# A change to a kernel

A Trainium2 kernel in raw Bass. Each change is traced through the code before it is run; then its result is given, and at the end why.

## The inputs

From the reference program:

~~~python
D_MODEL = 1024
BATCH = 1
SEQ = 512
DEPTH = 2
DEC_BATCH = 8
DEC_SEQ = 1
PAST_LEN = 512
PAGE_SIZE = 128
M_HEADS = 4
M_HEAD_DIM = 128
G_HEADS = 4
G_KEY_DIM = 64
G_VAL_DIM = 128
G_GATE_RANK = 16
G_GATE_TAU = 16.0
A_HEADS = 8
A_QK_DIM = 64
A_V_DIM = 128
CHUNK = 64
Q_BLOCK = 128
FFN_HIDDEN = 2816
CONV_WIDTH = 3
NORM_EPS = 1e-6
N_REC_LAYERS = (DEPTH + 1) // 2
N_ATT_LAYERS = DEPTH // 2
M_W = M_HEADS * M_HEAD_DIM
GK_W = G_HEADS * G_KEY_DIM
GV_W = G_HEADS * G_VAL_DIM
REC_IN_SIZES = (M_W, M_W, M_W, M_W, M_HEADS, M_HEADS, GK_W, GK_W, GV_W, GV_W, G_GATE_RANK)
REC_IN_W = sum(REC_IN_SIZES)
REC_OUT_W = M_W + GV_W
A_QK_W = A_HEADS * 2 * A_QK_DIM
A_V_W = A_HEADS * A_V_DIM
ATT_IN_W = 2 * A_QK_W + A_V_W
kernel_name = 'hybrid_mlstm_gla_diffattn_convffn_step'
~~~

The reference program's inputs, by name, type and shape:

~~~text
x_prompt: float32 [1, 512, 1024]
x_sample: float32 [8, 1, 1024]
state_mlstm_C: float32 [1, 8, 4, 128, 128]
state_mlstm_n: float32 [1, 8, 4, 128]
state_mlstm_m: float32 [1, 8, 4]
state_gla_S: float32 [1, 8, 4, 64, 128]
state_ffn_conv: float32 [2, 8, 2, 2816]
cache_k: float32 [1, 40, 128, 8, 128]
cache_v: float32 [1, 40, 128, 8, 128]
page_table: int32 [8, 4]
norm_mix_g: float32 [2, 1024]
norm_ffn_g: float32 [2, 1024]
rec_w_in: float32 [1, 1024, 3608]
rec_b_mgate: float32 [1, 8]
rec_w_gate_up: float32 [1, 16, 256]
rec_b_gate: float32 [1, 256]
rec_m_norm_g: float32 [1, 128]
rec_g_norm_g: float32 [1, 128]
rec_w_out: float32 [1, 1024, 1024]
att_w_in: float32 [1, 1024, 3072]
att_q_norm_g: float32 [1, 64]
att_k_norm_g: float32 [1, 64]
att_lambda_q1: float32 [1, 64]
att_lambda_k1: float32 [1, 64]
att_lambda_q2: float32 [1, 64]
att_lambda_k2: float32 [1, 64]
att_out_norm_g: float32 [1, 128]
att_w_out: float32 [1, 1024, 1024]
ffn_w_up: float32 [2, 1024, 2816]
ffn_w_gate: float32 [2, 1024, 2816]
ffn_conv_w: float32 [2, 3, 2816]
ffn_conv_b: float32 [2, 2816]
ffn_w_down: float32 [2, 2816, 1024]
~~~

## The kernel

This version passes the check below. Parts that the changes do not touch are left out, as marked.

~~~python
import math
from contextlib import ExitStack
import concourse.bass as bass
import numpy as np
from concourse import mybir
P = 128
D_MODEL, T, B = 1024, 512, 8
NT = T + B
HALF = NT // 2
KT = D_MODEL // P
M_HEADS, G_PAIRS, A_HEADS, A_QK = 4, 2, 8, 64
G_KEY = 64
# ... lines 13 to 17 left out
LC_M = 128
NC_M = T // LC_M
LC_G = 128
NC_G = T // LC_G
BLK, WIDE = 32, 64
# ... lines 23 to 26 left out
S_REC_IN = 29
# ... lines 28 to 33 left out
FIRST_SLABS = [28, 0, 4, 8, 12]
HEAD_SLABS = [[13, 1, 5, 9, 24, 25], [14, 2, 6, 10, 26, 27], [15, 3, 7, 11, 16, 17], [18, 19, 20, 21, 22, 23]]
REC_TILES = FIRST_SLABS + sum(HEAD_SLABS, [])
PER_HEAD = len(HEAD_SLABS[0])
# ... lines 38 to 43 left out
PARAMS = [("g_mix0", KT), ("g_ffn0", KT), ("g_mix1", KT), ("g_ffn1", KT),
# ... lines 45 to 58 left out
class Steps:
    def __init__(self, sem, names):
        self.sem, self.names = sem, names.split()
        self.n = len(self.names)
    def at(self, name, r=0):
        return r * self.n + self.names.index(name) + 1
    def all(self, r):
        return r * self.n
def build(nc, a):
    F32, F32R, I32 = mybir.dt.float32, mybir.dt.float32r, mybir.dt.int32
    ALU, ACT, AX = mybir.AluOpType, mybir.ActivationFunctionType, mybir.AxisListType
    V, S, G, TE = nc.vector, nc.scalar, nc.gpsimd, nc.tensor
    ds = bass.ds
    ctx = ExitStack()
    with ctx:
# ... lines 74 to 81 left out
        def sem(name):
            return ctx.enter_context(nc.semaphore(name))
# ... lines 84 to 101 left out
        sq = place("sq", [P, 2, NT], at=at)
        rstd = place("rstd", [P, NT], at=at)
# ... lines 104 to 134 left out
        kv = place("kv", [P, B, P], at=at)
        c_n = place("c_n", [P, 2 * P], at=at)
        w_s = place("w_s", [P, 3, B], at=at)
        nw = place("nw", [P, B], at=at)
        nq = place("nq", [P, B], at=at)
        v_ws = place("v_ws", [P, B], at=at)
        k_ws = place("k_ws", [P, B], at=at)
        den_s = place("den_s", [P, B], at=at)
        hnum_s = place("hnum_s", [P, B], at=at)
        e_negm = place("e_negm", [P, T], at=at)
# ... lines 145 to 147 left out
        h_head, den = sq[:, 1, :], rstd[:, 0:T]
# ... lines 149 to 181 left out
        ssum = ge[:, :]
# ... lines 183 to 228 left out
        ps = ctx.enter_context(nc.psum_tensor("ps", [P, 8, 512], F32))
        def p_(name, k=0, n=None):
# ... lines 231 to 236 stand in the diff
                if name in cols:
                    return t[:, cols[name][0]:cols[name][1]]
        def half(bank, h):
            return ps[:, bank + h, 0:HALF]
        def pair(bank):
            return ps[:, bank:bank + 2, 0:HALF]
        def two(ap):
            return ap.rearrange("p (a t) -> p a t", a=2)
        IDENT, ONES = c_("ident"), c_("ones")
# ... lines 246 to 249 left out
        drained = sem("drained")
# ... lines 251 to 260 left out
        squared, summed = sem("squared"), sem("summed")
        tile_free, x_hi, x_lo = sem("tile_free"), sem("x_hi"), sem("x_lo")
        n_row, n_high, n_low = sem("n_row"), sem("n_high"), sem("n_low")
        sP, sA = Steps(sem("sum_pe"), "sum"), Steps(sem("sum_act"), "lr rms")
        nA = Steps(sem("norm_act"), "lr rms hi0 hi1 hi2 hi3 hi4 hi5 hi6 hi7")
        nD = Steps(sem("norm_dve"), "n0 n1 lo0 n2 lo1 n3 lo2 n4 lo3 n5 lo4 n6 lo5 n7 lo6 lo7")
        nP = Steps(sem("norm_pe"), "sum")
        gtD = Steps(sem("gate_dve"), "f i neg lf b m lfm ms ri a nm r20 r21 r22 r23 s0 s1 s2 mo0")
        gtA = Steps(sem("gate_act"), "exp ln acol")
# ... lines 270 to 276 stand in the diff
        intra_in, inter_in, negm_in = sem("intra_in"), sem("inter_in"), sem("negm_in")
        rows_out, kb_in, qb_in = sem("rows_out"), sem("kb_in"), sem("qb_in")
# ... lines 279 to 287 left out
        gD = Steps(sem("gla_dve"), "n16 n8 n4 n2 n1 n0 s0 s1 s2 s3 kv ss")
        vP, vA, aS = Steps(sem("gla_v_pe"), "vt"), Steps(sem("gla_v_act"), "vt"), Steps(sem("gla_as_act"), "as")
        gG = Steps(sem("gla_pool"), "sa")
        v_rows_out, v_rows_in = ([sem(f"v_rows_{n}{i}") for i in range(G_PAIRS)] for n in ("out", "in"))
        early_free, early_done, late_done = sem("early_free"), sem("early_done"), sem("late_done")
# ... lines 293 to 300 left out
        aA = Steps(sem("att_act"), "sqq ex0 att0 ex1 sqk kr ex2 att1 ex3 att2 lrq rq vr att3 sqo se lrk rk lro ro vt orow")
# ... lines 302 to 310 left out
        bA = Steps(sem("first_act"), "sqs mask lrs rqs sqq turned kr sqk lrq rq lrk rk vr vt")
# ... lines 312 to 318 left out
        tA = Steps(sem("soft_act"), "ex sq lr rms hi")
        tG = Steps(sem("soft_pool"), "zero new0 new1")
        tD = Steps(sem("soft_dve"), "newc mt d1 d2 l1 l2 r v1 o1 o2 o3 c1 a mix lo")
# ... lines 322 to 325 left out
        def wait(eng, steps, name, r=0):
            eng.wait_ge(steps.sem, steps.at(name, r))
# ... lines 328 to 330 left out
        def _(sp):
# ... lines 332 to 338 left out
            def load_phase(name, groups):
                nk = dict((n, k) for n, _, k in PHASES)[name]
                first, end = groups
# ... lines 342 to 409 left out
        def _(pe):
            def multiply(name, hi, lo, i, s, bank, k_at, ks, first, last, ready=None, w_at=0, signal=True, free=None):
# ... lines 412 to 414 left out
                if is_a_wait(4 * i + (f + s - 3)):
                    pe.wait_ge(drained, 4 * i + (f + s - 3))
                for k in range(ks):
                    if ready is not None:
                        pe.wait_ge(*ready(w_at + k))
                    w = slice((w_at + k) * P, (w_at + k + 1) * P)
                    for h in range(2):
                        for w_part, m_part in ((w_hi, hi), (w_hi, lo), (w_lo, hi)):
                            start = first and k == 0 and w_part is w_hi and m_part is hi
                            stop = last and k == ks - 1 and w_part is w_lo
                            ins = TE.matmul(half(bank, h), w_part[:, buf, w],
                                            m_part[:, k_at + k, h * HALF:(h + 1) * HALF], start=start, stop=stop)
                    if free is not None and k < ks - 1:
                        ins.then_inc(free, 1)
                if signal:
                    ins.then_inc(slab_done, 1)
# ... lines 431 to 437 stand in the diff
                multiply(name, h_hi, h_lo, 0, 0, 0, KT - 1, 1, False, True, ready, w_at=KT - 1)
            def project(name, n, done=0, hi=h_hi, lo=h_lo, last_tiles=None, rooted=None):
                def group(i, slabs=4):
                    for s in range(slabs):
                        if not (isinstance(i, int) and 4 * i + s < done):
                            if rooted is not None and isinstance(i, int) and 4 * i + s == done + 1:
                                wait(pe, sA, "rms", rooted)
# ... lines 445 to 451 left out
                elif groups == 2:
# ... lines 453 to 460 left out
            def slab_part(n, buf, ks, bank, hi=h_hi, lo=h_lo):
                if ks[0] == 0:
                    pe.wait_ge(lo_split, n + 1)
                for k in ks:
                    w = slice(k * P, (k + 1) * P)
                    for g in range(2):
                        for w_part, m_part in ((w_hi, hi), (w_hi, lo), (w_lo, hi)):
                            ins = TE.matmul(half(bank, g), w_part[:, buf, w], m_part[:, k, g * HALF:(g + 1) * HALF],
                                            start=k == 0 and w_part is w_hi and m_part is hi,
                                            stop=k == KT - 1 and w_part is w_lo)
                if KT - 1 in ks:
# ... lines 472 to 483 stand in the diff
            for n in range(len(FIRST_SLABS)):
                if n == 4:
                    pe.wait_ge(drained, 3)
                    wait(pe, gtD, "a")
                    for c in range(NC_M):
# ... lines 489 to 492 left out
            def decay_up(p):
                for n in range(2):
                    ins = TE.matmul(half(6 * p, n), c_("w_gate_up")[64:80, p * P:(p + 1) * P],
                                    gates[64:80, n * HALF:(n + 1) * HALF], start=True, stop=True)
# ... lines 497 to 502 left out
            for h in range(M_HEADS):
                q, k, v = z[:, h, :], z[:, 4 + h, :], z[:, 8 + h, :]
                first = len(FIRST_SLABS) + PER_HEAD * h
# ... lines 506 to 530 stand in the diff
                    if c:
                        wait(pe, mD, f"cn{c - 1}", h)
                    TE.matmul(ps[:, 6, t], v_tok[:, c, :], e_mat[:, c, :], start=True, stop=c == 0)
                    ins = TE.matmul(ps[:, 7, t], ONES, e_mat[:, c, :], start=True, stop=c == 0) if c == 0 else None
                    if c:
                        TE.matmul(ps[:, 6, t], c_n[:, 0:P], q_w[:, t], start=False, stop=True)
                        TE.matmul(ps[:, 7, t], ONES, e_mat[:, c, :], start=True, stop=False)
                        ins = TE.matmul(ps[:, 7, t], c_n[:, P:2 * P], q_w[:, t], start=False, stop=True)
# ... lines 539 to 566 stand in the diff
                for t, (w_part, m_part) in enumerate(((w_hi, h_hi), (w_lo, h_hi), (w_hi, h_lo))):
                    if m == 0 and t == 2:
                        wait(pe, hD, "lo")
                    for k in range(KT // 2):
                        w = slice((m % 2 * 4 + k) * P, (m % 2 * 4 + k + 1) * P)
                        for g in range(2):
                            ins = TE.matmul(ps[:, bank + step * g, 0:HALF], w_part[:, n % 2, w],
                                            m_part[:, k, g * HALF:(g + 1) * HALF], start=t == 0 and k == 0,
                                            stop=t == 2 and k == KT // 2 - 1)
                ins.then_inc(slab_done if m % 2 else early_done, 1)
            def late(c, ks):
                n = F_OUT + S_OUT // 2 + c // 2
                if ks[0] == 0:
                    pe.wait_ge(lo_split, n + 1)
                    if c >= 4:
                        pe.wait_ge(drained, F_OUT + (1, 3, 3, 4)[c - 4])
                for k in ks:
                    w = slice((c % 2 * 4 + k) * P, (c % 2 * 4 + k + 1) * P)
                    for g in range(2):
                        for w_part, m_part in ((w_hi, h_hi), (w_hi, h_lo), (w_lo, h_hi)):
                            ins = TE.matmul(half(LATE_BANK[c], g), w_part[:, n % 2, w],
                                            m_part[:, 4 + k, g * HALF:(g + 1) * HALF],
                                            start=k == 0 and w_part is w_hi and m_part is h_hi,
# ... lines 590 to 611 left out
            wait(pe, vA, "vt")
            early(0, 0)
            pe.wait_ge(drained, S_REC_IN)
# ... lines 615 to 617 left out
            def within(p):
# ... lines 619 to 622 left out
                else:
                    wait(pe, mA, "rms", M_HEADS - 1)
# ... lines 625 to 649 left out
            def chunk_states(p):
                wait(pe, gA, "kdt", p)
                wait(pe, vA, "vt", p)
# ... lines 653 to 699 left out
            wait(pe, vA, "vt", 1)
# ... lines 701 to 725 left out
            pe.wait_ge(drained, FIRST["ffn0"] - 1)
# ... lines 727 to 742 left out
            pe.wait_ge(drained, FIRST["att_q"] + 5)
            pe.wait_ge(n_low, KT)
            slab_part(slab, slab % 2, range(KT // 2), 0, n_hi, n_lo)
            pe.wait_ge(drained, slab)
            wait(pe, lamD, "prod")
            TE.matmul(ps[:, 5, 0:2], ONES[0:64, :], lam[0:64, 0:2], start=True, stop=True).then_inc(lamP.sem, 1)
# ... lines 749 to 791 left out
            def head(h, u, first=False):
                n = FIRST["att_kv"] + 2 * (h + 1)
                bufs = (FIRST["att_kv"] % 2, (FIRST["att_kv"] + 1) % 2)
                def part(s, k0, k1):
                    slab_part(n + s, bufs[s], range(k0, k1), 0, n_hi, n_lo)
# ... lines 797 to 814 left out
                if first:
                    wait(pe, bA, "vt")
                else:
                    wait(pe, aA, "vt", h - 1)
# ... lines 819 to 858 left out
                TE.matmul(ps[:, 7, 0:16], ONES[0:16, :], s_dm[0:16, :], start=True, stop=True).then_inc(aP.sem, 1)
# ... lines 860 to 862 left out
                TE.matmul(ps[:, 4, :], ONES, sq3[:, 2, 0:T], start=True, stop=True).then_inc(aP.sem, 1)
# ... lines 864 to 867 left out
                TE.matmul(ps[:, 4, 0:16], ONES, s_sum[:, :], start=True, stop=True).then_inc(aP.sem, 1)
# ... lines 869 to 885 left out
            wait(pe, aA, "vt", H - 1)
# ... lines 887 to 902 left out
            TE.matmul(ps[:, 7, 0:16], ONES[0:16, :], s_dm[0:16, :], start=True, stop=True).then_inc(zP.sem, 1)
# ... lines 904 to 913 left out
            TE.matmul(ps[:, 3, 0:16], ONES, s_sum[:, :], start=True, stop=True).then_inc(zP.sem, 1)
            value_sums(1, 2, zP)
            wait(pe, tG, "new1")
            TE.matmul(ps[:, 1, 0:P], ONES, s_new[:, :], start=True, stop=True).then_inc(tP.sem, 1)
# ... lines 918 to 924 left out
            TE.matmul(ps[:, 4, :], ONES, sq3[:, 2, 0:T], start=True, stop=True).then_inc(zP.sem, 1)
# ... lines 926 to 932 left out
            wait(pe, tA, "sq")
            TE.matmul(ps[:, 7, 2 * P:2 * P + 64], ONES, s_r2[:, 0, :], start=True, stop=True).then_inc(tP.sem, 1)
# ... lines 935 to 941 left out
            pe.wait_ge(drained, FIRST["ffn1"] - 1)
# ... lines 943 to 945 left out
        def walk(eng, name, split, drain):
# ... lines 947 to 961 left out
            if loops > peeled:
                with eng.Fori(peeled, loops) as i:
# ... lines 964 to 968 left out
        def _(act):
            LN_EXP = "natural_log_exp_and_others"
            def rsqrt(out, total, n, steps, ln, r=0):
                S.activation(out, total, ACT.Ln, bias=eps[:, :], scale=1.0 / n).then_inc(steps.sem, 1)
                wait(act, steps, ln, r)
                return S.activation(out, out, ACT.Exp, scale=-0.5)
            def split(name, i, s, nk):
                n = FIRST[name] + s
                act.wait_ge(landed[n % RAW], 16 * (i + n // RAW + 1))
                if is_a_wait(4 * i + (n - 1)):
                    act.wait_ge(slab_done, 4 * i + (n - 1))
# ... lines 980 to 986 stand in the diff
                S.activation(h_hi[:, c, :], x[:, c, :], ACT.Copy, scale=p_(gain, c, 1)).then_inc(x_hi, 1)
            def out_squares(name, r, gain):
                def drain(i, s):
                    c = 4 * i + s
                    act.wait_ge(drained, FIRST[name] + c + 1)
# ... lines 992 to 994 left out
            def down_squares(name, r, gain):
                def drain(i, s):
                    if s % 2:
                        act.wait_ge(drained, 4 * i + (FIRST[name] + s + 1))
# ... lines 999 to 1001 left out
            def root(r, bank):
                wait(act, sP, "sum", r - 1)
                rsqrt(two(rstd[:, :]), pair(bank), D_MODEL, sA, "lr", r - 1).then_inc(sA.sem, 1)
            def norm(bank):
                wait(act, nP, "sum")
                wait(act, small, "eps")
                rsqrt(two(rstd[:, :]), pair(bank), D_MODEL, nA, "lr").then_inc(nA.sem, 1)
# ... lines 1009 to 1015 left out
                        act.wait_ge(n_row, c + 1)
                        S.copy(n_hi[:, c, :], hn[:, c % 2, :]).then_inc(n_high, 1)
# ... lines 1018 to 1024 stand in the diff
                else:
                    split("rec_out", 0, n + 2 - S_REC_IN, KT)
# ... lines 1027 to 1061 left out
            for n in range(2, len(FIRST_SLABS)):
                if n == 4:
                    wait(act, gtP, "acol")
                    S.copy(a_col[:, :, :], ps[:, 5, 0:4 * NC_M].rearrange("p (c h) -> p c h", h=4)).then_inc(gtA.sem, 1)
                rec_step(n)
            def size_of_decay(p):
                wait(act, lP, f"up{p}")
                S.activation(two(ln_t[:, p, :]), pair(6 * p), ACT.Abs, bias=p_("b_gate", p, 1)).then_inc(lA.sem, 1)
            def log_of_decay(p):
                wait(act, lA, f"abs{p}")
# ... lines 1072 to 1074 left out
            for h in range(M_HEADS):
                first = len(FIRST_SLABS) + PER_HEAD * h
                if h:
                    wait(act, mD, "rd", h - 1)
                else:
                    act.wait_ge(s_rows_in, 16)
                S.activation(w_s[:, :, :].rearrange("p a b -> p (a b)"), r_all[:, h, :], ACT.Exp).then_inc(mA.sem, 1)
                act.wait_ge(inter_in, 16 * (h + 1))
                S.activation(w_int[:, :], w_int[:, :], ACT.Exp).then_inc(mA.sem, 1)
                wait(act, mD, "em", h)
                for c in range(NC_M):
                    ins = S.activation(e_mat[:, c, :], e_mat[:, c, :], ACT.Exp, bias=a_col[:, c, h:h + 1])
                ins.then_inc(mA.sem, 1)
                rec_step(first)
                wait(act, mP, "ktr", h)
                S.copy(k_tok[:, :, :].rearrange("p c k -> p (c k)"), ps[:, 4, :]).then_inc(mA.sem, 1)
# ... lines 1091 to 1111 stand in the diff
                    S.copy(lev[:, len(LEVELS) + 1, :], z[:, 16, 0:T]).then_inc(dA.sem, 1)
                wait(act, mD, "hs2", h)
# ... lines 1114 to 1120 stand in the diff
            levels = lev[:, :, :].rearrange("p l t -> p (l t)")
            def same_time(p):
# ... lines 1123 to 1147 left out
            def values(p):
                wait(act, vP, "vt", p)
# ... lines 1150 to 1173 left out
            def sample_squares(p):
                wait(act, gP, "os", p)
                S.copy(g_os[:, :, :], ps[:, 5:7, 384:384 + B]).then_inc(gA.sem, 1)
                for hh in range(2):
                    S.activation(sq[:, hh, T:NT], ps[:, 5 + hh, 384:384 + B], ACT.Square, scale=Q_SCALE).then_inc(oA.sem, 1)
            def roots(p):
                for hh, bank in ((0, 3), (1, 5)):
                    wait(act, oP, f"ssq{hh}", p)
                    rsqrt(two(sq[:, hh, :]), pair(bank), P, oA, f"lr{hh}", p).then_inc(oA.sem, 1)
            def output_highs(p):
                for hh in range(2):
                    wait(act, oD, f"mix{hh}", p)
# ... lines 1186 to 1188 left out
            act.wait_ge(early_free, 1)
            wait(act, mD, "mix", M_HEADS - 1)
# ... lines 1191 to 1193 left out
            rec_step(S_REC_IN - 1)
# ... lines 1195 to 1203 left out
            squares(0)
            values(1)
            query_decays(1)
            sample_squares(0)
            split("rec_out", 0, 3, KT)
            far_decays(1)
            roots(0)
            output_highs(0)
            far_scores(1)
            near_scores(1)
            split("rec_out", 0, 4, KT)
            squares(1)
            sample_squares(1)
            roots(1)
            split("rec_out", 0, 5, KT)
            output_highs(1)
            def late_drain(c):
                act.wait_ge(drained, F_OUT + c + 1)
# ... lines 1222 to 1254 left out
            act.wait_ge(drained, F_KV)
# ... lines 1256 to 1260 left out
            rsqrt(qs_t[:, :, :].rearrange("p h b -> p (h b)"), ps[:, 6, 0:64], A_QK, bA, "lrs").then_inc(bA.sem, 1)
# ... lines 1262 to 1265 left out
            S.copy(two(kraw[:, :]), pair(0)).then_inc(bA.sem, 1)
            S.activation(two(sq3[:, 1, :]), pair(0), ACT.Square).then_inc(bA.sem, 1)
            wait(act, bP, "ssq")
            rsqrt(two(rs3[:, 0, :]), pair(2), A_QK, bA, "lrq").then_inc(bA.sem, 1)
            split("att_kv", 0, 2, KT)
            wait(act, bP, "ssk")
            rsqrt(two(rs3[:, 1, :]), pair(4), A_QK, bA, "lrk").then_inc(bA.sem, 1)
            act.wait_ge(slab_done, F_KV + 2)
            S.copy(two(vn[:, :]), pair(6)).then_inc(bA.sem, 1)
# ... lines 1275 to 1287 left out
            def head(h, u, i, h0):
# ... lines 1289 to 1303 left out
                S.activation(two(sq3[:, 1, :]), pair(0), ACT.Square).then_inc(aA.sem, 1)
                S.copy(two(kraw[:, :]), pair(0)).then_inc(aA.sem, 1)
# ... lines 1306 to 1311 left out
                rsqrt(two(rs3[:, 0, :]), pair(6), A_QK, aA, "lrq", h).then_inc(aA.sem, 1)
# ... lines 1313 to 1315 left out
                S.copy(two(vn[:, :]), pair(0)).then_inc(aA.sem, 1)
# ... lines 1317 to 1323 left out
                rsqrt(two(rs3[:, 1, :]), pair(2), A_QK, aA, "lrk", h).then_inc(aA.sem, 1)
                wait(act, aP, "sso", h)
                rsqrt(rs3[:, 2, 0:T], ps[:, 4, :], P, aA, "lro", h).then_inc(aA.sem, 1)
# ... lines 1327 to 1342 left out
            wait(act, aD, "mix", H - 1)
# ... lines 1344 to 1367 left out
            rsqrt(rs3[:, 2, 0:T], ps[:, 4, :], P, zA, "lro").then_inc(zA.sem, 1)
            wait(act, zD, "mix")
# ... lines 1370 to 1373 left out
            rsqrt(s_r2[:, 1, :], ps[:, 7, 2 * P:2 * P + 64], P, tA, "lr").then_inc(tA.sem, 1)
            wait(act, tD, "mix")
            S.copy(n_hi[:, :, T:NT], s_o2[:, :].rearrange("p (b h) -> p h b", b=B)).then_inc(tA.sem, 1)
            act.sem_inc(drained, 2 * A_HEADS)
# ... lines 1378 to 1382 left out
        def add_squares(eng, ops, r, c):
            eng.wait_ge(squared, KT * r + c + 1)
# ... lines 1385 to 1391 stand in the diff
            def split(name, i, s, nk):
                n = FIRST[name] + s
# ... lines 1394 to 1396 left out
            def norm(gain):
                wait(dve, nA, "rms")
# ... lines 1399 to 1402 left out
                for c in range(KT):
                    if c >= 2:
                        wait(dve, nD, f"lo{c - 2}")
                    V.scalar_tensor_tensor(out=hn[:, c % 2, :], in0=x[:, c, :], scalar=p_(gain, c, 1), in1=rstd[:, :],
# ... lines 1407 to 1416 left out
            def out_drain(name, r, gain):
                def drain(i, s):
# ... lines 1419 to 1421 left out
                    V.tensor_tensor(two(xc), two(xc), pair(2 * (s % 4)), ALU.add).then_inc(drained, 1)
                    low(r, gain, c)
                return drain
            def down_drain(name, r=0, gain=None):
                def drain(i, s):
                    if s % 2:
# ... lines 1428 to 1430 left out
                        V.tensor_tensor(two(xc), two(xc), pair(4 * (s // 2)), ALU.add).then_inc(drained, 2)
# ... lines 1432 to 1434 left out
            def q_drain(i, s):
                n = 4 * i + s
                dve.wait_ge(slab_done, FIRST["att_q"] + n + 1)
                if n == 0:
                    wait(dve, sA, "rms", 1)
                V.tensor_tensor(two(zq[:, n, :]), pair(2 * s), two(rstd[:, :]), ALU.mult).then_inc(drained, 1)
# ... lines 1441 to 1450 left out
            def ffn(layer):
                name = f"ffn{layer}"
                cw, cb, cs = (columns(PARAMS)[0][f"{n}{layer}"][0] for n in ("conv_w", "conv_b", "conv_s"))
                def drain(i, s):
# ... lines 1455 to 1460 left out
                    if s % 2 == 0:
# ... lines 1462 to 1464 left out
                        elif s == 0:
                            wait(dve, sA, "rms", 2 * layer)
                        V.tensor_tensor(two(u[:, 2:2 + NT]), pair(2 * (s % 4)), two(rstd[:, :]), ALU.mult).then_inc(fD.sem, 1)
# ... lines 1468 to 1473 left out
                        V.scalar_tensor_tensor(out=cc[:, T:NT], in0=col(cs, B, B, 2 * B), scalar=col(cw, FT),
# ... lines 1475 to 1478 left out
                        V.scalar_tensor_tensor(out=cc[:, T:NT], in0=col(cs, 0, B, 2 * B), scalar=col(cw),
                                               in1=cc[:, T:NT], op0=ALU.mult, op1=ALU.add).then_inc(fD.sem, 1)
                    else:
                        dve.wait_ge(fA.sem, fA.at("gelu", r))
                        V.tensor_tensor(ge[:, :], ge[:, :], rstd[:, :], ALU.mult).then_inc(fD.sem, 1)
                        dve.wait_ge(fD.sem, fD.at("scaled", r))
                        dve.wait_ge(slab_done, 4 * i + (FIRST[name] + s + 1))
                        V.tensor_tensor(two(pr[:, :]), two(ge[:, :]), pair(2 * (s % 4)), ALU.mult).then_inc(fD.sem, 1)
                        dve.wait_ge(fD.sem, fD.at("prod", r))
                        dve.sem_inc(drained, 2)
                        dve.wait_ge(fA.sem, fA.at("hi", r))
                        lo = a_lo[:, ds(m, 1), :] if not isinstance(m, int) else a_lo[:, m:m + 1, :]
                        hi = a_hi[:, ds(m, 1), :] if not isinstance(m, int) else a_hi[:, m:m + 1, :]
                        V.tensor_tensor(lo, pr[:, :].rearrange("p (o t) -> p o t", o=1), hi.bitcast(F32),
# ... lines 1493 to 1499 stand in the diff
            norm("g_mix0")
            split("rec_in", 0, 1, KT)
            split("rec_in", 0, 2, KT)
            dve.wait_ge(drained, 1)
# ... lines 1504 to 1540 left out
            def decay_input(p):
                wait(dve, lA, f"abs{p}")
                V.tensor_scalar(two(log_a[:, p, :]), pair(6 * p), p_("b_gate", p, 1), None, ALU.add).then_inc(lD.sem, 1)
# ... lines 1544 to 1553 left out
            for h in range(M_HEADS):
                q, k, v, gate = z[:, h, :], z[:, 4 + h, :], z[:, 8 + h, :], z[:, 12 + h, :]
                def rec_split(j):
                    n = len(FIRST_SLABS) + PER_HEAD * h + j + 2
                    if n < S_REC_IN:
                        split("rec_in", 0, n, KT)
                    else:
                        split("rec_out", 0, n - S_REC_IN, KT)
                dve.wait_ge(intra_in, 16 * (h + 1))
                V.tensor_tensor(e_mat[:, :, :], e_mat[:, :, :], cols_(c_("causal_T"), NC_M), ALU.add).then_inc(mD.sem, 1)
                wait(dve, mA, "wi", h)
                V.tensor_tensor(q_w[:, :], q[:, 0:T], w_int[:, :], ALU.mult).then_inc(mD.sem, 1)
                wait(dve, mA, "vt", h)
                for c in range(NC_M):
                    end = e_mat[:, c, P - 1:P]
                    V.tensor_scalar(v_end[:, c, 0, :], v_tok[:, c, :], end, K_SCALE, ALU.mult, ALU.mult)
                    ins = V.tensor_scalar(v_end[:, c, 1, :], ONES, end, K_SCALE, ALU.mult, ALU.mult)
                ins.then_inc(mD.sem, 1)
                wait(dve, mP, "scores", h)
                wait(dve, mD, "ve", h)
                flat = e_mat[:, :, :].rearrange("p c t -> p (c t)")
# ... lines 1575 to 1582 stand in the diff
                            dve.wait_ge(c_out, 16 * h)
                        V.tensor_copy(c_n[:, :], ps[:, 0, 0:2 * P]).then_inc(mD.sem, 1)
                    else:
                        wait(dve, mD, f"cn{c - 1}", h)
                        V.scalar_tensor_tensor(out=c_n[:, :], in0=c_n[:, :], scalar=w_int[:, (c + 1) * P - 1:(c + 1) * P],
# ... lines 1588 to 1600 stand in the diff
                                       op1=ALU.mult).then_inc(mD.sem, 1)
                V.tensor_tensor(nw[:, :], p_("n0", h * B, B), w_s[:, 0, :], ALU.mult).then_inc(mD.sem, 1)
                wait(dve, mD, "nw", h)
# ... lines 1604 to 1609 stand in the diff
                wait(dve, mD, "kv", h)
                V.tensor_tensor(c_s[:, :, :], c_s[:, :, :], kv[:, :, :], ALU.add).then_inc(mD.sem, 1)
                rec_split(3)
                wait(dve, mD, "cs", h)
                dve.wait_ge(qb_in, 16 * (h + 1))
                V.tensor_tensor(kv[:, :, :], c_s[:, :, :], row_q, ALU.mult).then_inc(mD.sem, 1)
                wait(dve, mD, "cq", h)
                V.tensor_reduce(hnum_s[:, :], kv[:, :, :], AX.X, ALU.add).then_inc(mD.sem, 1)
                wait(dve, mA, "abs_s", h)
                V.tensor_tensor(den_s[:, :], den_s[:, :], w_s[:, 1, :], ALU.max).then_inc(mD.sem, 1)
                wait(dve, mD, "dn", h)
                V.reciprocal(den_s[:, :], den_s[:, :]).then_inc(mD.sem, 1)
                wait(dve, mD, "rd", h)
                V.tensor_tensor(h_head[:, T:NT], hnum_s[:, :], den_s[:, :], ALU.mult).then_inc(mD.sem, 1)
                if h == M_HEADS - 1:
# ... lines 1625 to 1627 left out
                rec_split(4)
                wait(dve, mA, "rms", h)
                V.tensor_tensor(hn[:, 0, :], h_head[:, :], rstd[:, :], ALU.mult).then_inc(mD.sem, 1)
# ... lines 1631 to 1673 left out
            def early_drain(m, bank, step=1):
                if m % 2:
                    dve.wait_ge(slab_done, F_OUT + m // 2 + 1)
                else:
                    dve.wait_ge(early_done, m // 2 + 1)
                if step == 1:
                    ins = V.tensor_tensor(two(x[:, m, :]), two(x[:, m, :]), pair(bank), ALU.add)
                else:
                    for g in range(2):
                        t = slice(g * HALF, (g + 1) * HALF)
                        ins = V.tensor_tensor(x[:, m, t], x[:, m, t], ps[:, bank + step * g, 0:HALF], ALU.add)
                ins.then_inc(rD.sem, 1)
            def near(p):
# ... lines 1687 to 1690 left out
                for n in range(len(NEAR) + 2):
# ... lines 1692 to 1694 left out
                    part = ps[:, bank:bank + 2, (n % 2) * NC_G * WIDE:(n % 2 + 1) * NC_G * WIDE]
# ... lines 1696 to 1716 left out
            def sample_states(p):
# ... lines 1718 to 1721 left out
                wait(dve, gD, "kv", p)
                V.tensor_tensor(g_ss[:, :, :], g_ss[:, :, :], g_kv[:, :, :], ALU.add).then_inc(gD.sem, 1)
            def mixes(p):
                for hh, bank in ((0, 7), (1, 2)):
                    wait(dve, oA, f"rms{hh}", p)
                    V.tensor_tensor(g_h[:, hh, 0:T], ps[:, bank, :], sq[:, hh, 0:T], ALU.mult).then_inc(oD.sem, 1)
                    V.tensor_tensor(g_h[:, hh, T:NT], g_os[:, hh, :], sq[:, hh, T:NT], ALU.mult).then_inc(oD.sem, 1)
                    wait(dve, oD, f"t{hh}", p)
                    V.scalar_tensor_tensor(out=hn[:, hh, :], in0=g_h[:, hh, :], scalar=g_g8[:, :], in1=z[:, 24 + 2 * p + hh, :],
                                           op0=ALU.mult, op1=ALU.mult).then_inc(oD.sem, 1)
# ... lines 1732 to 1746 left out
            early_drain(0, 0)
            early_drain(1, 2, 5)
            decay_log(1)
            dve.wait_ge(c_out, 16 * M_HEADS)
            dve.wait_ge(cs_out, 16 * M_HEADS)
# ... lines 1752 to 1755 left out
            early_drain(2, 5)
            states(0)
            exponents(1, "near", 2, len(LEVELS))
            sample_states(0)
            early_drain(3, 3)
            split("rec_out", 0, 2, KT)
            own_factor(1)
            factors(1, "near", 2, len(LEVELS))
            exponents(1, "far", 0, 2)
            key_exponents(1)
            early_drain(4, 0)
            factors(1, "far", 0, 2)
            mixes(0)
            early_drain(5, 0)
            lows(0)
            end_factors(1)
            split("rec_out", 0, 3, KT)
            near(1)
            early_drain(6, 5)
            states(1)
            sample_states(1)
            split("rec_out", 0, 4, KT)
            early_drain(7, 0)
            mixes(1)
            split("rec_out", 0, 5, KT)
            lows(1)
            def late_drain(c):
# ... lines 1783 to 1788 left out
                V.tensor_tensor(two(xc), two(xc), pair(LATE_BANK[c]), ALU.add).then_inc(drained, 1)
# ... lines 1790 to 1833 left out
            def row_weights(k, pe_steps, steps, r):
                b = k % 2
                w = slice(0, (k + 1) * P)
                V.reciprocal(rs[:, b, :], sm[:, b, :]).then_inc(steps.sem, 1)
# ... lines 1838 to 2024 left out
            V.reciprocal(total, total).then_inc(tD.sem, 1)
# ... lines 2026 to 2041 left out
            wait(dve, tA, "rms")
# ... lines 2043 to 2051 left out
        def _(pool):
# ... lines 2053 to 2072 left out
            pool.dma_start(r_all[:, :, :], a["gate_s"].unsqueeze(0).to_broadcast([P, M_HEADS, 3 * B])).then_inc(s_rows_in, 16)
            gate_row(2, 0)
            pool.dma_start(a["o_m"], m_out[:, :]).then_inc(outs, 16)
            def sample_rows(h):
                for n in range(2):
                    pool.wait_ge(drained, REC_TILES.index(4 * n + h) + 1)
# ... lines 2079 to 2081 left out
            for h in range(M_HEADS):
                if h:
                    pool.wait_ge(cs_out, 16 * h)
                    wait(pool, mD, "cq", h - 1)
# ... lines 2086 to 2233 left out
    before = (i[:, None] <= i[None, :])
# ... lines 2235 to 2248 left out
def kernel(**inputs):
# ... lines 2250 to 2279 left out
    def ffn_slabs(layer):
        up, gate = slabs(v["ffn_w_up"][layer]), slabs(v["ffn_w_gate"][layer])
# ... lines 2282 to 2329 left out
~~~

## The check

Each version is built for the chip and then run in the instruction-level simulator with its race detector on. The run must end, and the outputs must be finite and agree with the reference within bounds. A version can fail by a data race, a semaphore race, a deadlock, NaN or inf, wrong values, a read of memory that it has not written, or a refusal by the build. The simulator fills memory that was never written with NaN and refuses most reads of bytes that still belong to an earlier tile.

## Change 1, to the kernel above

~~~diff
--- before.py
+++ after.py
@@ -231,6 +231,7 @@
             lo, hi = columns(PARAMS)[0][name]
             return par[:, lo + k:(hi if n is None else lo + k + n)]
         LATE_BANK = (0, 4, 2, 6, 0, 2, 4, 6)
+        PART_BANK = (2, 2, 4, 2, 4, 4)
         def c_(name):
             for table, t in ((CONSTS, cst), (CONSTS_REC, crec), (CONSTS_ATT, catt)):
                 cols = columns(table)[0]
@@ -270,7 +271,7 @@
         gtP = Steps(sem("gate_pe"), "acol")
         mP = Steps(sem("mlstm_pe"), "scores vtr ktr num0 st0 num1 st1 num2 st2 num3 st3 dens ssq")
         mA = Steps(sem("mlstm_act"), "ws wi e kt vt en abs abs_s sq lr rms")
-        mD = Steps(sem("mlstm_dve"), "em qw ve p cn0 cn1 cn2 cn3 nend den rden h vw kw nw ns nq kv cs cq hs dn rd hs2 t mix")
+        mD = Steps(sem("mlstm_dve"), "em qw ve p cn0 cn1 cn2 cn3 nend vw kw nw ns nq den rden h kv cs cq hs dn rd hs2 t mix")
         hA, hD = Steps(sem("mlstm_out_act"), "hi"), Steps(sem("mlstm_out_dve"), "lo")
         mG = Steps(sem("mlstm_pool"), "cw")
         gates_out, s_rows_in = sem("gates_out"), sem("s_rows_in")
@@ -431,7 +432,7 @@
             def first_slab(name, r, bank):
                 ready = lambda k: (x_lo, KT * (r - 1) + k + 1)
                 multiply(name, h_hi, h_lo, 0, 0, 0, 0, KT - 1, True, False, ready, signal=False)
-                pe.wait_ge(summed, KT * r + KT - 1)
+                pe.wait_ge(summed, KT * r + KT)
                 for g in range(2):
                     ins = TE.matmul(half(bank, g), ONES, ssum[:, g * HALF:(g + 1) * HALF], start=True, stop=True)
                 ins.then_inc(sP.sem, 1)
@@ -472,12 +473,9 @@
                     ins.then_inc(slab_done, 1)
                 return ins
             def norm(bank):
-                pe.wait_ge(summed, KT - 1)
+                pe.wait_ge(summed, KT)
                 for h in range(2):
-                    TE.matmul(half(bank, h), ONES, ssum[:, h * HALF:(h + 1) * HALF], start=True, stop=False)
-                pe.wait_ge(squared, KT)
-                for h in range(2):
-                    ins = TE.matmul(half(bank, h), ONES, sq[:, (KT - 1) % 2, h * HALF:(h + 1) * HALF], start=False, stop=True)
+                    ins = TE.matmul(half(bank, h), ONES, ssum[:, h * HALF:(h + 1) * HALF], start=True, stop=True)
                 ins.then_inc(nP.sem, 1)
             pe.wait_ge(par_in, 32)
             norm(6)
@@ -506,25 +504,30 @@
                 def part(j, k0=0, k1=KT):
                     n = first + j
                     if k0 == 0:
-                        pe.wait_ge(drained, n)
-                    slab_part(n, n % 2, range(k0, k1), 2)
+                        if j == 2:
+                            wait(pe, mA, "vt", h)
+                        elif j:
+                            pe.wait_ge(drained, (0, n, 0, n - 1, n - 1, n)[j])
+                        elif h:
+                            wait(pe, mA, "rms", h - 1)
+                    slab_part(n, n % 2, range(k0, k1), PART_BANK[j])
                 if h == 0:
                     pe.wait_ge(drained, len(FIRST_SLABS))
                     wait(pe, gtA, "acol")
                 else:
-                    wait(pe, mA, "abs", h - 1)
+                    wait(pe, mA, "abs_s", h - 1)
                 for c in range(NC_M):
                     t = slice(c * P, (c + 1) * P)
                     ins = TE.matmul(ps[:, 7, t], k[:, t], q[:, t], start=True, stop=True)
                 ins.then_inc(mP.sem, 1)
                 part(0)
-                if h:
-                    wait(pe, mA, "rms", h - 1)
+                pe.wait_ge(drained, first)
                 for bank, rows in ((5, v), (4, k)):
                     for c in range(NC_M):
                         ins = TE.transpose(ps[:, bank, c * P:(c + 1) * P], rows[:, c * P:(c + 1) * P], IDENT)
                     ins.then_inc(mP.sem, 1)
                 part(1)
+                part(2, 0, 2)
                 wait(pe, mD, "p", h)
                 for c in range(NC_M):
                     t = slice(c * P, (c + 1) * P)
@@ -539,28 +542,30 @@
                     ins.then_inc(mP.sem, 1)
                     TE.matmul(ps[:, c % 2, 0:2 * P], k_tok[:, c, :], v_end[:, c, :, :].rearrange("p a v -> p (a v)"),
                               start=True, stop=True).then_inc(mP.sem, 1)
-                    part(2, 2 * c, 2 * c + 2)
+                    if c < NC_M - 1:
+                        part(2, 2 * c + 2, 2 * c + 4)
                 part(3)
                 if h == M_HEADS - 1:
                     wait(pe, mD, "cn3", h)
                     decay_up(0)
+                wait(pe, mA, "abs", h)
                 wait(pe, mD, "nq", h)
-                TE.matmul(ps[:, 6, 0:B], ONES, nq[:, :], start=True, stop=True).then_inc(mP.sem, 1)
+                TE.matmul(ps[:, 7, 0:B], ONES, nq[:, :], start=True, stop=True).then_inc(mP.sem, 1)
                 part(4)
                 wait(pe, mA, "sq", h)
                 wait(pe, mD, "kv", h)
                 for n in range(2):
-                    ins = TE.matmul(half(4, n), ONES, sq[:, 0, n * HALF:(n + 1) * HALF], start=True, stop=True)
+                    ins = TE.matmul(half(2, n), ONES, sq[:, 0, n * HALF:(n + 1) * HALF], start=True, stop=True)
                 ins.then_inc(mP.sem, 1)
                 if h < M_HEADS - 1:
                     part(5)
             decay_up(1)
             pe.wait_ge(drained, S_REC_IN - 1)
-            slab_part(S_REC_IN - 1, (S_REC_IN - 1) % 2, range(KT // 2), 2).then_inc(early_free, 1)
+            slab_part(S_REC_IN - 1, (S_REC_IN - 1) % 2, range(KT // 2), 4).then_inc(early_free, 1)
             wait(pe, lD, "z0")
             wait(pe, lA, "abs0")
             v_chunks(0)
-            slab_part(S_REC_IN - 1, (S_REC_IN - 1) % 2, range(KT // 2, KT), 2)
+            slab_part(S_REC_IN - 1, (S_REC_IN - 1) % 2, range(KT // 2, KT), 4)
             def early(m, bank, step=1):
                 n = F_OUT + m // 2
                 pe.wait_ge(lo_split, n + 1)
@@ -980,7 +985,7 @@
                 S.copy(w_hi[:, n % 2, 0:nk * P], raw[:, n % RAW, 0:nk * P]).then_inc(hi_split, 1)
             def square(r, i, c):
                 if c >= 2 or not isinstance(i, int) or i:
-                    act.wait_ge(summed, 2 * i + (max(KT * r - 1, 0) + c - 1))
+                    act.wait_ge(summed, 2 * i + (KT * r + c - 1))
                 xc = x[:, 2 * i + c, :] if isinstance(i, int) else x[:, ds(2 * i + c, 1), :].rearrange("p o t -> p (o t)")
                 S.activation(sq[:, c % 2, :], xc, ACT.Square).then_inc(squared, 1)
             def high(gain, c):
@@ -1018,7 +1023,7 @@
             def rec_step(n):
                 act.wait_ge(slab_done, n + 1)
                 out = gates[:, :] if REC_TILES[n] == 28 else z[:, REC_TILES[n], :]
-                bank = 2 * (n % 4) if n < len(FIRST_SLABS) else 2
+                bank = 2 * (n % 4) if n < len(FIRST_SLABS) else PART_BANK[(n - len(FIRST_SLABS)) % PER_HEAD]
                 S.copy(two(out), pair(bank)).then_inc(drained, 1)
                 if n + 2 < S_REC_IN:
                     split("rec_in", 0, n + 2, KT)
@@ -1091,21 +1096,20 @@
                 S.copy(v_tok[:, :, :].rearrange("p c k -> p (c k)"), ps[:, 5, :]).then_inc(mA.sem, 1)
                 act.wait_ge(negm_in, 16 * (h + 1))
                 S.activation(e_negm[:, :], e_negm[:, :], ACT.Exp).then_inc(mA.sem, 1)
+                rec_step(first + 1)
                 act.wait_ge(drained, first + 1)
-                gate = (z[:, 12:14, :], z[:, 14, :], z[:, 15, :], None)[h]
-                if gate is not None:
+                if h < M_HEADS - 1:
+                    gate = (z[:, 12:14, :], z[:, 14, :], z[:, 15, :])[h]
                     S.activation(gate, gate, ACT.Sigmoid)
-                if h == 2:
+                else:
                     S.activation(z[:, 24:28, :], z[:, 24:28, :], ACT.Silu)
-                if gate is not None:
-                    S.preload_act_table_set(LN_EXP)
-                rec_step(first + 1)
+                S.preload_act_table_set(LN_EXP)
                 wait(act, mP, "num3", h)
                 S.activation(den[:, :], ps[:, 7, :], ACT.Abs).then_inc(mA.sem, 1)
                 rec_step(first + 2)
                 rec_step(first + 3)
                 wait(act, mP, "dens", h)
-                S.activation(den_s[:, :], ps[:, 6, 0:B], ACT.Abs).then_inc(mA.sem, 1)
+                S.activation(den_s[:, :], ps[:, 7, 0:B], ACT.Abs).then_inc(mA.sem, 1)
                 if h == M_HEADS - 1:
                     size_of_decay(0)
                     log_of_decay(0)
@@ -1114,7 +1118,7 @@
                 S.activation(sq[:, 0, :], h_head[:, :], ACT.Square).then_inc(mA.sem, 1)
                 rec_step(first + 4)
                 wait(act, mP, "ssq", h)
-                rsqrt(two(rstd[:, :]), pair(4), P, mA, "lr", h).then_inc(mA.sem, 1)
+                rsqrt(two(rstd[:, :]), pair(2), P, mA, "lr", h).then_inc(mA.sem, 1)
                 if h < M_HEADS - 1:
                     rec_step(first + 5)
             TAU = 1.0 / 16.0
@@ -1385,7 +1389,7 @@
             if c == 0:
                 ops.tensor_copy(ssum[:, :], sq[:, 0, :]).then_inc(summed, 1)
             else:
-                eng.wait_ge(summed, max(KT * r - 1, 0) + c)
+                eng.wait_ge(summed, KT * r + c)
                 ops.tensor_tensor(ssum[:, :], ssum[:, :], sq[:, c % 2, :], ALU.add).then_inc(summed, 1)
         @block.vector
         def _(dve):
@@ -1493,7 +1497,7 @@
                                         ALU.subtract).then_inc(fD.sem, 1)
                 wait(dve, pads, "pad", layer)
                 walk(dve, name, split, drain)
-            for c in range(KT - 1):
+            for c in range(KT):
                 add_squares(dve, V, 0, c)
             dve.wait_ge(par_in, 32)
             split("rec_in", 0, 0, KT)
@@ -1575,8 +1579,9 @@
                 V.scalar_tensor_tensor(out=flat, in0=ps[:, 7, :], scalar=K_SCALE, in1=flat, op0=ALU.mult,
                                        op1=ALU.mult).then_inc(mD.sem, 1)
                 rec_split(0)
-                rec_split(1)
                 for c in range(NC_M):
+                    if c == 2:
+                        rec_split(1)
                     wait(dve, mP, f"st{c}", h)
                     if c == 0:
                         if h:
@@ -1588,13 +1593,6 @@
                                                in1=ps[:, c % 2, 0:2 * P], op0=ALU.mult, op1=ALU.add).then_inc(mD.sem, 1)
                 wait(dve, mD, "cn3", h)
                 V.tensor_copy(n_end[:, h:h + 1], c_n[:, P:P + 1]).then_inc(mD.sem, 1)
-                wait(dve, mA, "abs", h)
-                V.tensor_tensor(den[:, :], den[:, :], e_negm[:, :], ALU.max).then_inc(mD.sem, 1)
-                wait(dve, mD, "den", h)
-                V.reciprocal(den[:, :], den[:, :]).then_inc(mD.sem, 1)
-                rec_split(2)
-                wait(dve, mD, "rden", h)
-                V.tensor_tensor(h_head[:, 0:T], ps[:, 6, :], den[:, :], ALU.mult).then_inc(mD.sem, 1)
                 V.scalar_tensor_tensor(out=v_ws[:, :], in0=v[:, T:NT], scalar=K_SCALE, in1=w_s[:, 2, :], op0=ALU.mult,
                                        op1=ALU.mult).then_inc(mD.sem, 1)
                 V.scalar_tensor_tensor(out=k_ws[:, :], in0=k[:, T:NT], scalar=K_SCALE, in1=w_s[:, 2, :], op0=ALU.mult,
@@ -1604,6 +1602,13 @@
                 V.tensor_tensor(n_s[:, h, :], nw[:, :], k_ws[:, :], ALU.add).then_inc(mD.sem, 1)
                 wait(dve, mD, "ns", h)
                 V.tensor_tensor(nq[:, :], n_s[:, h, :], q[:, T:NT], ALU.mult).then_inc(mD.sem, 1)
+                wait(dve, mA, "abs", h)
+                V.tensor_tensor(den[:, :], den[:, :], e_negm[:, :], ALU.max).then_inc(mD.sem, 1)
+                wait(dve, mD, "den", h)
+                V.reciprocal(den[:, :], den[:, :]).then_inc(mD.sem, 1)
+                rec_split(2)
+                wait(dve, mD, "rden", h)
+                V.tensor_tensor(h_head[:, 0:T], ps[:, 6, :], den[:, :], ALU.mult).then_inc(mD.sem, 1)
                 dve.wait_ge(kb_in, 16 * (h + 1))
                 V.tensor_tensor(kv[:, :, :], row_k, rows(v_ws[:, :], P), ALU.mult).then_inc(mD.sem, 1)
                 wait(dve, mG, "cw", h)
~~~

### Trace

1. The hunks, in order.
 - PART_BANK = (2,2,4,2,4,4) is new: a PSUM pair per part j.
 - mD's names are reordered: vw kw nw ns nq now precede den rden h.
 - first_slab and norm wait on `summed` KT*r+KT and KT. The split last matmul in norm goes.
 - PE part(): new waits for bank reuse. Scores wait on abs_s, the transposes on drained first, part(2) starts earlier.
 - dens moves to bank 7, ssq to pair 2, and the last rec slab to pair 4.
 - ACT: square's wait, rec_step's bank, rec_step(first+1) ahead of the sigmoid, den_s and rstd banks.
 - DVE: `summed` counts, KT squares, rec_split(1) at c == 2, and den/rden/h after nq.

2. Sums of squares. `for c in range(KT)` makes DVE add 8, so summed reaches 8 in round 0. Step c waits KT*0+c. ACT's square(0, c=2) waits 1, and c=7 waits 6, which is the add of c=5, the last reader of sq slot 1. Norm waits 8. Round r starts from 8r, and first_slab waits 8r+8. For r ≥ 1 the old code used 8r-1+c in add_squares, so eight adds already ran there, with total 8r+7; the new base 8r fits. The c == 0 copy has no visible summed wait, but `squared` is waited on, and ssum's previous reader in PE precedes the norm root. The loop form 2i + (8r + c - 1) gives the add of index 2i+c-2, the slot's last reader. The first_slab wait was KT*r+KT-1 in total units with offset -1, and now is KT*r+KT. Consistent.

3. mD order. Increments on DVE in new order: em, qw, ve, p, cn0..3, nend, v_ws (vw), k_ws (kw), nw, ns, nq, den, rden, h, kv. Code: tensor_copy nend, v_ws, k_ws, nw, n_s, nq, max (den), reciprocal (rden), h_head (h), kv. It matches the 27 names, whose number is unchanged. Waits by name follow. The `ns` add reads k_ws, covered by the wait between lines left out or by "nw", which follows kw.

4. Slab indices. For head h, first = 5+6h and part j is slab n = first+j. `drained` n means n slabs evacuated. Part(0) in pair 2, for h=0: PE has waited drained ≥ 5, so banks are free. For h ≥ 1: the pair's last uses are ssq (2,3), read by rsqrt Ln; wait mA rms h-1 covers it. Part(1) pair 2: waits drained n = first+1, meaning part 0 evacuated. Closed.

5. Part(2) uses pair 4 (banks 4,5), which held the k and v transposes. It waits mA "vt" h: names "ws wi e kt vt", so both copies are done. Part(3) pair 2 waits drained n-1 = first+2: parts 0 and 1 evacuated. Closed. Part(4) pair 4 waits drained first+3: part 2 evacuated. Part(5) pair 4 waits drained first+5: part 4 evacuated. Part 4's bank 4/5 at h=3 is followed by the last slab.

6. Transposes to 5 and 4 wait drained ≥ first: the previous head's part 5 (slab first-1) evacuated. For h=0 it is 5, met. Their sources k and v are slabs of the previous head, indices 4+h and 8+h: HEAD_SLABS[0] = [13,1,5,9,24,25] gives q,k,v 1,5,9 and they are drained before. But the scores for head h run before that wait, reading tiles 5+… drained: for h=1 they read z[5] and z[1], slabs 7 and 6 (indices 5+2, 5+1), drained ≥ 8 implied by part 4's and 5's waits (part 5 waits drained 10). Closed.

7. Does the ACT order reach these waits? ACT at head h: rec_step(first) waits slab_done first+1, from part(0). Then mP ktr: the transposes wait drained first, already met. Then kt, vt, en, rec_step(first+1) waits part(1), which waits drained first+1, incremented by rec_step(first). Fine. Part(1) also needs its splits: lo_split n+1 for n = first+1. DVE splits slab first+2 in rec_split(0), and rec_split(j) gives n = first+j+2. So part 0 and part 1 rest on slabs split in the previous head at rec_split(4) → first_prev+6 = first, and rec_split(5), left out or seen at the end, → first+1. Unchanged.

8. Part(2) needs lo_split first+3, by rec_split(0), which comes after DVE's "p". PE now runs part(2,0,2) before waiting mD "p". DVE: em, qw, wait mA vt, ve, wait mP "scores", p, rec_split(0), all without PE's later outputs. rec_split(0) needs hi of slab first+2, from ACT's rec_step(first), which splits n+2 = first+2. Its slot first%2 frees after slab_done first+1. No cycle.

9. rec_split(1) handles slab first+3, at c == 2. It needs ACT's split of first+3 inside rec_step(first+1), which needs slab_done first+2: part(1) done. The lo write may reuse the buffer of slab first+1, done too. PE before st1: num0, st0, part(2,2,4), num1 waits cn0; cn0 and cn1 come before rec_split(1). Part(3) follows; st2's wait is after rec_split(1). Closed: part(3) needs it after c=3.

10. rec_split(2) handles slab first+4, needing ACT rec_step(first+2), which waits slab_done first+3, part(2) done at c=2. ACT order: num3, abs, rec_step(first+2). DVE waits mA abs beforehand. Part(3) does not need slab first+4. Part(4) does; dens comes before part(4) and waits nq, now before den. Good.

11. Bank 7 users: scores (h), dens-ones matmuls, read by den Abs, then dens into 7[0:8]. PE waits mA abs before dens. Scores of h+1 wait abs_s. P read of bank 7 by DVE precedes num via "p". At h=3 decay_up(0) writes half(0,n), banks 0 and 1, after cn3; decay_up(1) writes banks 6,7: it needs bank 7 read by abs_s and bank 6 read by h. PE before decay_up(1): waited mA sq 3, which comes after hs2 and abs_s on ACT, and mD kv, after h. Closed.

12. Bank 6: num(h+1) writes ps[:,6] after mD "p" h+1, later than h of head h on DVE, whose queue is strict FIFO in the Trainium skill's PSUM page and whose increments count in order. Closed. The old dens in bank 6 is gone.

13. ssq to pair 2 waits mA sq h and kv. Pair 2 held part(3), slab first+3. On ACT rec_step(first+3) precedes sq, and PE's wait sq implies its copy has finished. ssq read by ACT before part 0 of h+1 by rms. For h=3, pair 2's next users: early(...) with bank 2 after left-out waits; early_drain(1,2,5) uses banks 2 and 7. The visible `wait(pe, mA, "rms", M_HEADS - 1)` stands in within(p); the line before early(1) is out of view, but early(0,0) uses bank 0.

14. The last slab, index 28, in pair 4 = PART_BANK[(28-5)%6=5] = 4, agrees with ACT rec_step(28). Before it PE waits drained 28: part 4 of head 3 (slab 27) evacuated. v_chunks(0) is sited between the two halves. Its bank could formerly be chosen with 4/5 free. After slab 28 is in pair 4 with its group open, what does v_chunks(0) write? Its lines are out of view. ACT's `values` reads vt, and `wait(pe, vA, "vt")` precedes early(0,0), then PE waits drained S_REC_IN.

15. Is v_chunks's bank inferable? decay_up(0) holds 0/1, decay_up(1) 6/7, and formerly slab 28 held 2/3, leaving 4/5. With `wait(pe, lD, "z0")` and `wait(pe, lA, "abs0")` just before v_chunks, both are exactly the readers of half(6*p) for p = 0, banks 0/1: log_a and ln_t. Those waits free pair 0, so v_chunks(0) writes there rather than in 4/5. No collision follows from the printed lines.

16. Table placement. ACT now rec_step(first+1), then waits drained first+1 and runs Sigmoid on gate z[12:14] at h=0: z13 is slab 5 and z12 is slab 4, where drained first+1 = 6 covers both. h=1: z14, slab 11, first+1=12. h=2: z15, slab 17. At h=3 Silu covers z[24:28]: slabs 9,10,15,16, all drained earlier. Silu moved from h=2; its readers, `mixes`, come after head 3. Drained first+1 at h=3 is 24. Sigmoid at h is read as `gate` by the mix of head h, after rms. ACT is in order, and the rms wait covers it. The preload after it restores Exp/Ln, in time for Ln. The z[12:14] at h=0 covers z13, slab 5, needed for gate 1. Fine.

17. DVE and ACT same-engine hazards. kraw-like copy rec_step(first+1) writes z[1+..], other tile than the gate. `hi` of slab first+3 is split earlier; it waits slab_done first+2, met by its own rec_step wait. e_negm: read by den's max on DVE, now later; its refill by the next head's row DMA is ordered by a left-out pool wait on a named mD step, presumably den or later. nq in SBUF is rewritten next head after dens; DVE passes abs_s first. w_int's last column is read by cn, unaffected. v_ws and k_ws are rewritten next head after kv, which DVE itself waits for before cs.

18. DVE's den read of `den` = rstd[:,0:T]: written by ACT Abs, before which norm's previous rstd was read by DVE t of head h-1. ACT's Abs waits num3 h, which follows p h on DVE, which follows t. Closed. h_head is sq[:,1], unaffected by ssq's sq[:,0].

19. Weighing: the riskiest new access is slab 28 in pair 4 held open across v_chunks(0), whose waits on pair 0's readers point elsewhere; next is part(2) over the transposes, closed by `wait(pe, mA, "vt", h)`. Every count and bank traced closes, so a pass is expected, with residual risk in the unseen waits.

Verdict before the run: it passes the check (chance of passing: 77 in 100).

### Result

The version passed the check. It also gave the right result on a Trainium2 chip.

## Why change 1 passed

A near version failed with a data race:

~~~text
PsumBankConflict: PSUM bank conflict (core 0): DVE READ(ps) and the earlier PE WRITE(ps) both use PSUM bank 6, partitions 0-31, and nothing orders them: the earlier instruction is PE instruction #469 and engine DVE is only synchronized with PE instructions through #420.
Prior Instruction I-1619 :  PE Matmult wait:S[mlstm_dve]>=14 out=[dt.float32@ps_set+3072:[[4096, 128], [1, 8]]] in=[dt.float32@nq_94_set:[[8, 128], [1, 8]], dt.float32@cst_50_set+128:[[256, 128], [1, 128]]] start_tensor_calc=True stop_tensor_calc=True tile_size=(128, 128) tile_position=(0, 0)  update:S[mlstm_pe]++1
[cut]
~~~

From that version to this one (the hunks that bear on the fault; 3 others are left out):

~~~diff
--- before.py
+++ after.py
@@ -516,5 +516,5 @@
                     wait(pe, gtA, "acol")
                 else:
-                    wait(pe, mA, "abs", h - 1)
+                    wait(pe, mA, "abs_s", h - 1)
                 for c in range(NC_M):
                     t = slice(c * P, (c + 1) * P)
@@ -549,6 +549,7 @@
                     wait(pe, mD, "cn3", h)
                     decay_up(0)
+                wait(pe, mA, "abs", h)
                 wait(pe, mD, "nq", h)
-                TE.matmul(ps[:, 6, 0:B], ONES, nq[:, :], start=True, stop=True).then_inc(mP.sem, 1)
+                TE.matmul(ps[:, 7, 0:B], ONES, nq[:, :], start=True, stop=True).then_inc(mP.sem, 1)
                 part(4)
                 wait(pe, mA, "sq", h)
@@ -1109,5 +1110,5 @@
                 rec_step(first + 3)
                 wait(act, mP, "dens", h)
-                S.activation(den_s[:, :], ps[:, 6, 0:B], ACT.Abs).then_inc(mA.sem, 1)
+                S.activation(den_s[:, :], ps[:, 7, 0:B], ACT.Abs).then_inc(mA.sem, 1)
                 if h == M_HEADS - 1:
                     size_of_decay(0)
~~~

The easiest place to break is the eight-column matmul on `nq`. The change moves `nq` ahead of `den`, `rden` and `h` in `mD`, so `wait(pe, mD, "nq", h)` no longer implies that DVE has read `ps[:, 6, :]` for `h_head[:, 0:T]`.

The near version still wrote that matmul to bank 6. Its message names a PE Matmult with `wait:S[mlstm_dve]>=14`, and `nq` is the 14th name, so this is head 0. The output offset is 3072 = 6 x 512, bank 6. The message gives only a DVE READ in that bank; the one DVE read of bank 6 printed in the head loop is the `h_head` multiply.

Here the output is `ps[:, 7, 0:B]`. Bank 7 has its own late reader, `S.activation(den[:, :], ps[:, 7, :], ACT.Abs)`, which `nq` does not cover either. `wait(pe, mA, "abs", h)` covers it. ACT then reads bank 7 again for `den_s`, and `wait(pe, mA, "abs_s", h - 1)` holds back the next head's scores. Bank 6 is reused only after `h`: `wait(pe, mD, "kv", h)` stands before the ssq matmuls, and `kv` (18th) follows `h` (17th).

The deciding rule, that two engines may not use one PSUM bank and quadrant unordered, comes from the message and the Trainium skill's PSUM page.

The trace in hindsight. The forecast was right. Step 11 decided it: PE waits `abs` before the bank 7 matmul, and the next scores wait `abs_s`. Step 12 notes that the bank 6 write is gone, without saying that `nq` before `h` made it unsafe.

Two steps have a false sentence. Step 3 says "It matches the 27 names"; `mD` has 26, with `nq` 14th, `h` 17th and `mix` 26th. The order it lists is right. Step 16 says that the Sigmoid at `h` is read as `gate` by the mix of head h. That holds only at head 0, for `z[:, 12, :]`: `gate` is `z[:, 12 + h, :]`, so `z[:, 13, :]`, `z[:, 14, :]` and `z[:, 15, :]` are each read one head after their Sigmoid. The ordering is still safe, since ACT runs the Sigmoid before the `rms` that the mix waits on.

Step 19 ranks slab 28 in pair 4 as the riskiest access, while the near failure was at the `nq` matmul. Steps 13 to 15 and part of 17 rest on left-out lines: the banks of `v_chunks(0)`, which were inferred, the waits before `early(1, ...)`, and the `e_negm` refill. The pass shows that the checker found no conflict there, and the chip result was right.

To carry over. When a producer step is moved earlier in a semaphore's order, list each PSUM read that its wait used to cover, and check that the matmul behind that wait has another wait or another bank, including the new bank's own readers.
